# A change to a kernel

A Trainium2 kernel in raw Bass. Each change is traced through the code before it is run; then its result is given, and at the end why.

## The inputs

From the reference program:

~~~python
D_MODEL = 1024
BATCH = 1
SEQ = 128
DEPTH = 2
DEC_BATCH = 1
DEC_SEQ = 256
PAST_LEN = 128
GRID_W = 64
N_EVEN = (DEPTH + 1) // 2
N_ODD = DEPTH // 2
D_A = D_MODEL // 2
D_B = D_MODEL - D_A
A_HEADS = 4
A_DK = D_A // A_HEADS
A_DV = D_A // A_HEADS
B_HEADS = 8
B_DH = D_B // B_HEADS
NA_ROWS = 8
NA_COLS = 16
CHUNK = 32
Q_BLOCK = 128
CONV_W = 3
D_FF = ((8 * D_MODEL // 3 + 127) // 128) * 128
N_MOD = 9
AB_IN = 5 * D_A + 3 * D_B
EPS = 1e-6
LB_MAX = 1.0 - 1e-4
kernel_name = "hybrid_hgrn2_natten_shortconv_diffusion_step"
_drawn_inputs = setup_inputs
def setup_inputs(seed: int = 0) -> dict:
    key = jax.random.key(seed)
    ks = jax.random.split(key, 24)
    D = D_MODEL
    def nrm(k, shape, s):
        return jax.random.normal(k, shape, jnp.float32) * s
    return {
        'x_prompt': nrm(ks[0], (BATCH, SEQ, D), 1.0),
        'x_sample': nrm(ks[1], (DEC_BATCH, DEC_SEQ, D), 1.0),
        'c': nrm(ks[2], (DEC_BATCH, D), 1.0),
        'state_hgrn': nrm(ks[3], (DEC_BATCH, N_EVEN, 2, A_HEADS, A_DK, A_DV), 0.5),
        'cache_k': nrm(ks[4], (DEC_BATCH, N_EVEN, B_HEADS, PAST_LEN, B_DH), 1.0),
        'cache_v': nrm(ks[5], (DEC_BATCH, N_EVEN, B_HEADS, PAST_LEN, B_DH), 1.0),
        'c_ctx': nrm(ks[6], (D,), 1.0),
        'mod_w': nrm(ks[7], (DEPTH, D, N_MOD * D), D ** -0.5),
        'mod_b': nrm(ks[8], (DEPTH, N_MOD * D), 0.02),
        'norm_pre': 1.0 + nrm(ks[9], (DEPTH, 3, D), 0.02),
        'norm_post': 1.0 + nrm(ks[10], (DEPTH, 3, D), 0.02),
        'ffn_w_in': nrm(ks[11], (DEPTH, 2, D, 2 * D_FF), D ** -0.5),
        'ffn_w_out': nrm(ks[12], (DEPTH, 2, D_FF, D), D_FF ** -0.5),
        'ab_w_in': nrm(ks[13], (N_EVEN, D, AB_IN), D ** -0.5),
        'ab_w_out': nrm(ks[14], (N_EVEN, D_A + D_B, D), (D_A + D_B) ** -0.5),
        'a_lb': nrm(ks[15], (N_EVEN, 2, D_A), 1.0),
        'a_gnorm': 1.0 + nrm(ks[16], (N_EVEN, A_DV), 0.02),
        'b_rpb': nrm(ks[17], (N_EVEN, B_HEADS, 2 * NA_ROWS - 1, 2 * NA_COLS - 1), 0.1),
        'cv_w_in': nrm(ks[18], (N_ODD, D, 3 * D), D ** -0.5),
        'cv_conv': nrm(ks[19], (N_ODD, CONV_W, D), CONV_W ** -0.5),
        'cv_w_out': nrm(ks[20], (N_ODD, D, D), D ** -0.5),
    }
def setup_inputs(seed=0):
    import zlib
    import numpy as np
    out = dict(_drawn_inputs(seed))
    spreads = {}
    factors = {'norm_post': 2.95, 'a_gnorm': 4.979, 'b_rpb': 5.025}
    for name, (base, spread) in spreads.items():
        noise = np.random.default_rng([zlib.crc32(name.encode()), seed]).standard_normal(out[name].shape)
        drawn = base * np.exp(spread * noise) if base else spread * noise
        out[name] = __import__('jax').numpy.asarray(drawn.astype(out[name].dtype))
    for name, factor in factors.items():
        out[name] = (out[name] * factor).astype(out[name].dtype)
    return out
~~~

## The kernel

This version passes the check below. Parts that the changes do not touch are left out, as marked.

~~~python
from contextlib import ExitStack
import numpy as np
import concourse.bass as bass
from concourse import mybir
P = 128
D_MODEL, SEQ, DEC_SEQ, DEPTH = 1024, 128, 256, 2
NT = SEQ + DEC_SEQ
GROUPS = ((0, SEQ), (SEQ, NT))
KD = D_MODEL // P
D_FF = 2816
KF = D_FF // P
D_A = D_MODEL // 2
HEADS_A, HEADS_B, DH = 4, 8, 64
AB_IN = 8 * D_A
GRID_W, NA_COLS, NA_ROWS, ROWS = 64, 16, 8, DEC_SEQ // 64
RPB_W, RPB_H = 2 * NA_COLS - 1, 2 * NA_ROWS - 1
TOKS = NT // P
UNITS = HEADS_A * TOKS
EPS = 1e-6
LB_MAX = 1.0 - 1e-4
LEVELS = 7
PADDED = NT + 3
RING = 6
NEG = -1e30
# ... lines 25 to 27 left out
ALU = mybir.AluOpType
ACT = mybir.ActivationFunctionType
AX = mybir.AxisListType
PAR_MOD, PAR_PRE, PAR_POST, PAR_CONV, PAR_LB, PAR_GN, PAR_COND = 0, 144, 192, 240, 264, 272, 273
PAR_ROWS = 289
SUBLAYERS = (("ffn", 0), ("even", 0), ("ffn", 1), ("ffn", 2), ("odd", 0), ("ffn", 3))
HALF = (0.5, 1.0, 0.5, 0.5, 1.0, 0.5)
MIDDLE = ("modA", "modC", "modE", "modG", "modI")
BETWEEN = ("modB", "modD", "modF", "modH", "modJ")
MOD_GROUPS = {"mod0": 2, "modA": 1, "modB": 2, "modC": 6, "modD": 1, "modE": 1, "modF": 1, "modG": 1, "modH": 1,
              "modI": 1, "modJ": 1}
def first_group(st):
    names = list(MOD_GROUPS)
    return sum(MOD_GROUPS[n] for n in names[:names.index(st)])
MOD_BANK = [7 - g % 2 for g in range(18)]
MOD_BANK[5:11] = [3, 2, 3, 7, 2, 7]
def between(s):
    st = BETWEEN[s - 1]
    return [first_group(st) + n for n in range(MOD_GROUPS[st])] if s else []
# ... lines 47 to 62 left out
    return np.eye(P, dtype=np.float32), masks, window[order], flip
def plan():
    stages, slot, split, mod = {}, 0, 0, 0
    kinds = []
    def add(name, n, kind):
        nonlocal slot, split, mod
        stages[name] = dict(a=slot, m=split, q=mod, n=n)
        slot += n
        for _ in range(n):
            if kind == "split":
                split += 1
            else:
                mod += 1
            kinds.append((kind, split, mod))
    add("mod0", 4 * MOD_GROUPS["mod0"], "mod")
    for s, (kind, _) in enumerate(SUBLAYERS):
        add(f"in{s}", {"ffn": 22, "even": 16, "odd": 12}[kind], "split")
# ... lines 80 to 85 left out
def trunk(nc, x_prompt, x_sample, c, state_hgrn, cache_k, cache_v, c_ctx, mod_w, mod_b, norm_pre, norm_post,
          ffn_w_in, ffn_w_out, ab_w_in, ab_w_out, a_lb, a_gnorm, b_rpb, cv_w_in, cv_conv, cv_w_out,
          identity, level_masks, window_mask, flip_scaled,
          y_prompt, y_sample, state_new, cache_k_new, cache_v_new, upto=6):
    stages, kinds = plan()
    ctx = ExitStack()
    with ctx:
        def sb(name, shape, dt=F32):
            return ctx.enter_context(nc.sbuf_tensor(name, shape, dt))
        def sem(name):
            return ctx.enter_context(nc.semaphore(name))
        X = sb("X", [P, KD, NT])
        RAW = sb("RAW", [P, RING, 8, 256])
        WH = sb("WH", [P, 4, 8, P], F32R)
        WL = sb("WL", [P, 4, 8, P], F32R)
        TT = sb("TT", [P, 4, NT])
        SQ = sb("SQ", [P, 2, NT])
        ACC = sb("ACC", [P, NT])
        ROOT = sb("ROOT", [P, NT])
        RSTD = sb("RSTD", [P, NT])
        IDENT = sb("IDENT", [P, P])
        ONES = sb("ONES", [P, P])
        LMASK = sb("LMASK", [P, 2 * LEVELS, P // 2], I32)
        WINDOW = sb("WINDOW", [P, GRID_W])
        FLIP = sb("FLIP", [P, P])
        PAR = sb("PAR", [P, NT])
        COND = sb("COND", [P, KD, 32])
        ROWS = sb("ROWS", [P, 256])
        MOD = sb("MOD", [P, 144, 2])
        CA = sb("CA", [P, 6, KD, 2])
        CC = sb("CC", [P, 6, KD, 2])
        LBT = sb("LBT", [P, 4, 8])
        SMALL = sb("SMALL", [P, 3, 4])
        EPSC = sb("EPSC", [P, 1])
        with nc.sbuf_tensor("OUTF", [P, KD, NT], F32) as OUTF:
            pass
        HH = sb("HH", [P, KD, NT], F32R)
        HL = sb("HL", [P, KD, NT], F32R)
        MIX_WORDS = 17152
        with nc.sbuf_tensor("AH", [P, KF, NT], F32R) as AH:
            with nc.sbuf_tensor("AL", [P, KF, NT], F32R) as AL:
                pass
        MIX = sb("MIX", [P, MIX_WORDS])
        def mix(at, *shape):
            n = int(np.prod(shape))
            v = MIX[:, at:at + n]
            if len(shape) == 2:
                return v.rearrange("p (a b) -> p a b", a=shape[0])
            if len(shape) == 3:
                return v.rearrange("p (a b c) -> p a b c", a=shape[0], b=shape[1])
            return v
        W15 = 4 * NT
        BQ, BK, BV = mix(0, 4, NT), mix(W15, 4, NT), mix(2 * W15, TOKS, 512)
        BIAS = mix(3 * W15, 6, GRID_W)
        CKT, CV = mix(3 * W15 + 384, 4, P), mix(3 * W15 + 896, HEADS_B, DH)
        AT0 = 3 * W15 + 1408
        QF, KFW, FF, FB, KBW, V, G = (mix(AT0 + i * W15, 4, NT) for i in range(7))
        VT = mix(AT0 + 5 * W15, TOKS, 512)
        CKR = TT[:, :, :].rearrange("p a b -> p (a b)")[:, 0:512]
        QB = BK
        ATT = mix(2 * W15, UNITS, P)
        ST = mix(3 * W15 + 384, 8, P)
        OUTM = mix(AT0 + 2 * W15, KD, NT)
        KS = TT[:, :, :].rearrange("p a b -> p (a b)").rearrange("p (u t) -> p u t", u=UNITS)
        KTOK = TT[:, :, :].rearrange("p a b -> p (a b)")[:, 0:1024].rearrange("p (h j t) -> p h j t", h=2, j=4)
        KOUT = SQ[:, :, :].rearrange("p a b -> p (a b)")[:, 0:512]
        CB, CG = mix(0, KD, PADDED), mix(KD * PADDED, KD, PADDED)
        U = mix(2 * KD * PADDED, 2, PADDED)
        Y = mix((2 * KD + 2) * PADDED, PADDED)
        OUTC = mix((2 * KD + 3) * PADDED + 1, KD, NT)
        XS = mix(0, TOKS, D_MODEL)
        PS = TT[:, 0:1, :].rearrange("p a (t n) -> p (a t) n", t=3)
        bank = [ctx.enter_context(nc.psum_tensor(f"bank{i}", [P, 512], F32)) for i in range(8)]
        raw_landed = [sem(f"raw_landed{i}") for i in range(RING)]
        setup_landed = sem("setup_landed")
        x_landed = sem("x_landed")
        half_hi = sem("half_hi")
        half_ready = sem("half_ready")
        half_used = sem("half_used")
        mod_used = sem("mod_used")
        mod_rows = sem("mod_rows")
        mod_turned = sem("mod_turned")
        mod_cols = sem("mod_cols")
        coef_ready = sem("coef_ready")
        coef_step = sem("coef_step")
        tp_done = sem("tp_done")
        par_ready = sem("par_ready")
        cond_ready = sem("cond_ready")
        lb_step = sem("lb_step")
        const_set = sem("const_set")
        x_ready = sem("x_ready")
        xsq_done = sem("xsq_done")
        stat_done = sem("stat_done")
# ... lines 179 to 190 left out
        sq_added = sem("sq_added")
        delta = sem("delta")
        out_scaled = sem("out_scaled")
        proj_out = sem("proj_out")
# ... lines 195 to 212 left out
        def ring_at(st, j):
            return (stages[st]["a"] + j) % RING, (stages[st]["a"] + j) // RING
        def src_of(st, n):
            def cols(w, col, k0=0, k1=8):
                return w.rearrange("(k p) n -> p k n", p=P)[:, k0:k1, bass.ds(col, 256)]
# ... lines 218 to 222 left out
            if kind == "ffn":
                if st.startswith("in"):
                    return cols(ffn_w_in[f // 2, f % 2], (n // 2) * 256 + (n % 2) * D_FF), 8
                q, r = divmod(n, 3)
                return cols(ffn_w_out[f // 2, f % 2], q * 256, 8 * r, min(8 * r + 8, KF)), min(8, KF - 8 * r)
            if kind == "even":
                if st.startswith("in"):
# ... lines 230 to 232 left out
        AB_ORDER = [10, 11, 14, 15, 12, 13, 0, 1, 6, 7, 2, 3, 4, 5, 8, 9]
        def used(st, n, b):
            return 4 + 2 * (stages[st]["m"] + n) + b + 1
        def split_act(e, st, jj, nk, i=0):
# ... lines 237 to 240 left out
                def half(b=b):
                    if b == 0:
                        e.wait_ge(raw_landed[p], (i + uses + 1) * 16)
                    e.wait_ge(half_used, i * 12 + (2 * m + b + 1))
                    e.activation(WH[:, (2 * m + b) % 4, 0:nk, :], RAW[:, p, 0:nk, b * P:(b + 1) * P],
                                 ACT.Copy).then_inc(half_hi, 1)
                yield_b.append(half)
            return yield_b
        def split_dve(e, st, jj, nk, i=0):
            out = []
            p, _ = ring_at(st, jj)
            m = stages[st]["m"] + jj
            for b in range(2):
                def half(b=b):
                    k = (2 * m + b) % 4
                    e.wait_ge(half_hi, i * 12 + (2 * m + b + 1))
                    e.tensor_tensor(WL[:, k, 0:nk, :], RAW[:, p, 0:nk, b * P:(b + 1) * P],
                                    WH[:, k, 0:nk, :].bitcast(F32), ALU.subtract).then_inc(half_ready, 1)
                out.append(half)
            return out
        def out_nk(st, n):
            kind = SUBLAYERS[int(st[-1])][0]
            return min(8, KF - 8 * (n % 3)) if kind == "ffn" and st.startswith("out") else 8
        def ahead(e, split, s, part, n):
            st, n2 = f"{part}{s}", n + 2
            if n2 >= stages[st]["n"]:
                if part == "out" or SUBLAYERS[s][0] == "even":
                    return [lambda: None] * 2
                st, n2 = f"out{s}", n2 - stages[st]["n"]
            return split(e, st, n2, out_nk(st, n2))
        def ffn_pairs(e, body):
            body(0, 0)
            with e.Fori(0, 3) as i:
                for j in (2, 4, 6):
                    body(i, j)
            body(0, 20)
        def pe_half(e, st, jj, xh, xl, nk, out, first, last, i=0):
            H = 2 * stages[st]["m"] + jj
            e.wait_ge(half_ready, i * 12 + (H + 1))
            k = H % 4
            for kk in range(nk):
                e.matmul(out, WH[:, k, kk, :], xh(kk), start=(first and kk == 0), stop=False)
                e.matmul(out, WH[:, k, kk, :], xl(kk), start=False, stop=False)
                mm = e.matmul(out, WL[:, k, kk, :], xh(kk), start=False, stop=(last and kk == nk - 1))
            mm.then_inc(half_used, 1)
        def pe_four(e, st, outs, order, ready):
            H = 2 * stages[st]["m"]
# ... lines 288 to 297 left out
                        mm.then_inc(half_used, 1)
                yield
        def cols3(t):
            return t[:, 0:NT]
        hh = lambda kk: HH[:, kk, :]
        hl = lambda kk: HL[:, kk, :]
        def halves(t, b):
            return t.rearrange("p h n -> p (h n)").rearrange("p (m w i) -> p m w i", w=2, i=b)
        def total(t, b, side):
            v = halves(t, b)[:, :, side, 0:1]
            return v.broadcast_to([P, UNITS * P // (2 * b), b])
        PREP = 17
        block = ctx.enter_context(nc.Block())
        @block.sync
        def _(sp):
            xr = [x_prompt[0], x_sample[0, 0:P], x_sample[0, P:2 * P]]
            for t in range(TOKS):
                sp.dma_start(XS[:, t, :], xr[t]).then_inc(x_landed, 16)
            sp.dma_start(IDENT[:], identity).then_inc(setup_landed, 16)
            rows = [(PAR_MOD, mod_b.rearrange("l (t p) -> (l t) p", p=P)),
                    (PAR_PRE, norm_pre.rearrange("l j (t p) -> (l j t) p", p=P)),
                    (PAR_POST, norm_post.rearrange("l j (t p) -> (l j t) p", p=P)),
                    (PAR_CONV, cv_conv.rearrange("o w (t p) -> (o w t) p", p=P)),
                    (PAR_LB, a_lb.rearrange("o w (t p) -> (o w t) p", p=P)),
                    (PAR_GN, a_gnorm),
                    (PAR_COND, c_ctx.rearrange("(t p) -> t p", p=P)),
                    (PAR_COND + 8, c[0].rearrange("(t p) -> t p", p=P))]
            n_par = 0
            for r0, src in rows:
                done, n = 0, src.shape[0]
                while done < n:
                    tile, at = divmod(r0 + done, P)
                    k = min(n - done, P - at)
                    sp.dma_start(PS[at:at + k, tile, :], src[done:done + k, :]).then_inc(setup_landed, 16)
                    done += k
                    n_par += 1
            assert n_par == 10, n_par
            sp.dma_start(LMASK[:], level_masks).then_inc(setup_landed, 16)
            sp.dma_start(WINDOW[:], window_mask).then_inc(setup_landed, 16)
            sp.dma_start(FLIP[:], flip_scaled).then_inc(setup_landed, 16)
            def load(st, jj, src, nk, i=0):
                p, _ = ring_at(st, jj)
                return sp.dma_start(RAW[:, p, 0:nk, :], src).then_inc(raw_landed[p], 16)
            def wait_ring(g):
                if g >= RING:
                    kind, m, q = kinds[g - RING]
                    if kind == "split":
                        sp.wait_ge(half_ready, 2 * m)
                    else:
                        sp.wait_ge(mod_used, q)
            for st, d in stages.items():
                if not st.startswith("mod") and int(st[-1]) >= upto or st == BETWEEN[min(upto, 5) - 1] and upto < 6:
                    break
                if st.startswith("in") and SUBLAYERS[int(st[-1])][0] == "ffn":
                    for n in range(RING):
                        wait_ring(d["a"] + n)
                        load(st, n, *src_of(st, n))
                    w = ffn_w_in[SUBLAYERS[int(st[-1])][1] // 2, SUBLAYERS[int(st[-1])][1] % 2]
                    w = w.rearrange("(k p) n -> p k n", p=P)
                    with sp.Fori(0, 2) as i:
                        for j in range(RING):
                            sp.wait_ge(half_ready, i * 12 + 2 * (d["m"] + j + 1))
                            col = i * 768 + (768 + (j // 2) * 256 + (j % 2) * D_FF)
                            load(st, j, w[:, :, bass.ds(col, 256)], 8)
                    for n in range(18, 22):
                        wait_ring(d["a"] + n)
                        load(st, n, *src_of(st, n))
                else:
                    for n in range(d["n"]):
                        wait_ring(d["a"] + n)
                        load(st, n, *src_of(st, n))
        @block.gpsimd
        def _(pool):
            pool.memset(ONES[:], 1.0)
            pool.memset(COND[:], 0.0)
            pool.memset(EPSC[:], EPS).then_inc(const_set, 1)
            def first_splits(st):
                pool.wait_ge(half_ready, 2 * stages[st]["m"])
                for n in range(2):
                    for half in split_dve(pool, st, n, 8):
                        half()
            def scale_out(s, OUT):
                pool.wait_ge(rstd_done, 2 * s + 2)
                pool.wait_ge(out_done, 4 + 8 * (s + 1))
                for pp in (2, 3):
                    o = OUT[:, 2 * pp:2 * pp + 2, :]
                    pool.tensor_tensor(o, o, RSTD[:].rearrange("p (a n) -> p a n", a=1).broadcast_to([P, 2, NT]),
                                       ALU.mult).then_inc(out_scaled, 1)
            first_splits("in0")
            scale_out(0, OUTF)
            if upto < 2:
                return
            first_splits("in1")
            pool.wait_ge(setup_landed, 16 * 14)
            pool.wait_ge(h_ready, 16)
            pool.dma_start(CKR, cache_k[0, 0].rearrange("h t d -> t h d")).then_inc(ctx_landed, 16)
            pool.dma_start(CV, cache_v[0, 0].rearrange("h t d -> t h d")).then_inc(ctx_landed, 16)
            for h in range(HEADS_B):
                if h >= 1:
                    pool.wait_ge(s_mm, 3 * h)
                for j in range(2):
                    off = h * RPB_H * RPB_W + (5 - j) * RPB_W + NA_COLS - 1 - (GRID_W - 1)
                    pool.dma_start(BIAS[64 * j:64 * j + 64], bass.AP(
                        tensor=b_rpb.tensor, offset=b_rpb.offset + off,
                        ap=[[1, GRID_W], [RPB_W, 6], [1, GRID_W]])).then_inc(bias_landed, 16)
                pool.wait_ge(bias_landed, 32 * (h + 1))
                pool.tensor_tensor(BIAS, BIAS, WINDOW[:].rearrange("p (a b) -> p a b", a=1)
                                   .broadcast_to([P, 6, GRID_W]), ALU.add).then_inc(bias_ready, 1)
            pool.wait_ge(pv_done, 24)
            pool.dma_start(ST, state_hgrn[0, 0].rearrange("w h k v -> k (w h) v")).then_inc(state_landed, 16)
            pool.wait_ge(sig_done, 1)
            for h in range(HEADS_A):
                pool.tensor_scalar(KFW[:, h, :], KFW[:, h, :], LBT[:, 3, h:h + 1], None,
                                   ALU.mult).then_inc(k_scaled, 1)
            for lv in range(LEVELS):
                b = 1 << lv
                for w in range(2):
                    pool.wait_ge(lvl_mm, 2 * lv + w + 1)
                    if lv == 0:
                        pool.wait_ge(prep, PREP)
                    else:
                        pool.wait_ge(lvl_t, 2 * (lv - 1) + w + 1)
                    k = halves((KFW, KBW)[w], b)[:, :, w, :]
                    pool.tensor_tensor(k, k, total((FF, FB)[w], b, 1 - w), ALU.mult).then_inc(lvl_k, 1)
            first_splits("out1")
            for s in range(1, upto):
                scale_out(s, {"ffn": OUTF, "even": OUTM, "odd": OUTC}[SUBLAYERS[s][0]])
                if s + 1 < upto:
                    first_splits(f"in{s + 1}")
        @block.scalar
        def _(act):
            act.wait_ge(par_ready, 1)
            act.wait_ge(const_set, 1)
            act.activation(COND[:, :, 0:2], PAR[:, PAR_COND:PAR_COND + 16].rearrange("p (g k) -> p k g", g=2),
                           ACT.Silu).then_inc(cond_ready, 1)
            act.wait_ge(lb_step, 1)
            act.activation(LBT[:, 0, :], LBT[:, 1, :], ACT.Exp).then_inc(lb_step, 1)
            def mod_rows_out(g):
                B = bank[MOD_BANK[g]]
                act.wait_ge(mod_used, 4 * g + 4)
                if g >= 1:
                    act.wait_ge(mod_turned, g)
                act.activation(ROWS[:], B[:, 0:256], ACT.Copy).then_inc(mod_rows, 1)
            def mod_cols_out(g):
                B = bank[MOD_BANK[g]]
                act.wait_ge(mod_turned, g + 1)
                act.activation(MOD[:, 8 * g:8 * g + 8, :].rearrange("p t g -> p (t g)"), B[:, 0:16],
                               ACT.Copy).then_inc(mod_cols, 1)
            def root(src, n_in, when):
                act.wait_ge(*when)
                act.activation(ROOT[:], cols3(src), ACT.Sqrt, bias=EPSC[:, 0:1],
                               scale=1.0 / n_in).then_inc(root_done, 1)
            def pre(s):
                groups = between(s)
                for pp in range(4):
                    act.wait_ge(x_ready, 4 * s + pp + 1)
                    if pp >= 2:
                        act.wait_ge(stat_done, 5 * s + pp - 1)
                    act.activation(SQ[:] if pp % 2 == 0 else TT[:, 2:4, :], X[:, 2 * pp:2 * pp + 2, :],
                                   ACT.Square).then_inc(xsq_done, 1)
                    split_act(act, f"in{s}", pp // 2, 8)[pp % 2]()
                    if pp == 1 and len(groups) == 2:
                        mod_rows_out(groups[0])
                if s:
# ... lines 462 to 465 left out
                act.wait_ge(coef_ready, 3 * s + 2)
                for d in range(KD):
                    act.wait_ge(h_scaled, 8 * s + d + 1)
                    for g, (t0, t1) in enumerate(GROUPS):
# ... lines 470 to 472 left out
            def out_tile(s, OUT, st, n, b, d):
                act.wait_ge(half_used, used(st, n, b))
                if d >= 2:
                    act.wait_ge(sq_added, 8 * s + d - 1)
                act.activation(SQ[:, d % 2, :], cols3(bank[4 + d % 4]), ACT.Square).then_inc(out_sq, 1)
                if d == 0:
                    act.wait_ge(coef_ready, 3 * s + 3)
                for g, (t0, t1) in enumerate(GROUPS):
                    a = act.activation(OUT[:, d, t0:t1], bank[4 + d % 4][:, t0:t1], ACT.Copy,
                                       scale=CC[:, s, d, g:g + 1])
                a.then_inc(out_done, 1)
            def post(s):
                root(bank[0], D_MODEL, (stat_done, 5 * s + 5))
# ... lines 486 to 512 left out
            def even(s):
                def proj(tau):
                    part, q = divmod(AB_ORDER[tau // 2] * 2 + tau % 2, 4)
                    halves_ahead = ahead(act, split_act, s, "in", tau // 2)
                    if part in (3, 7):
# ... lines 518 to 592 left out
                def head_root(h):
                    act.wait_ge(o_stat, h + 1)
                    if h >= 1:
                        act.wait_ge(o_step, 3 * (h - 1) + 1)
                    act.activation(ROOT[:], cols3(bank[h]), ACT.Sqrt, bias=EPSC[:, 0:1],
                                   scale=1.0 / P).then_inc(o_root, 1)
# ... lines 599 to 659 left out
            for n in range(2 * TOKS):
# ... lines 661 to 663 left out
                act.dma_start([y_prompt[0][:, half], y_sample[0, 0:P, half], y_sample[0, P:2 * P, half]][t],
                              XS[:, t, half]).then_inc(y_stored, 16)
            act.wait_ge(y_stored, 32 * TOKS)
        @block.vector
        def _(dve):
            dve.sem_inc(gated, 2)
            dve.sem_inc(act_ready, 2)
            dve.wait_ge(tp_done, 1)
            dve.tensor_copy(PAR[:, 0:PAR_ROWS], bank[0][:, 0:PAR_ROWS]).then_inc(par_ready, 1)
            lb_in = PAR[:, PAR_LB:PAR_LB + 8]
# ... lines 674 to 681 left out
            dve.wait_ge(lb_step, 5)
            dve.tensor_scalar(LBT[:, 2, :], LBT[:, 3, :], 0.0, LB_MAX, ALU.max, ALU.min).then_inc(lb_step, 1)
            dve.wait_ge(lb_step, 6)
            dve.tensor_scalar(LBT[:, 3, :], LBT[:, 2, :], -1.0, 1.0, ALU.mult, ALU.add).then_inc(lb_step, 1)
            for d in range(KD):
                dve.wait_ge(tp_done, 2 + d)
                x = dve.tensor_copy(X[:, d, :], cols3(bank[1 + d % 4]))
                if d % 2:
                    x.then_inc(x_ready, 1)
                else:
                    x.then_inc(delta, 1)
            def coefficients(g):
                m = MOD[:, 8 * g:8 * g + 8, :]
# ... lines 695 to 709 left out
            def rstd(n):
                dve.wait_ge(root_done, n)
                dve.reciprocal(RSTD[:], ROOT[:]).then_inc(rstd_done, 1)
                dve.wait_ge(rstd_done, n)
# ... lines 714 to 720 left out
                def scaled(d):
                    if d >= 2:
                        dve.wait_ge(h_hi, 8 * s + d - 1)
                        dve.wait_ge(h_full, 8 * s + d - 1)
                    dve.tensor_tensor(TT[:, d % 2, :], X[:, d, :], RSTD[:], ALU.mult).then_inc(h_scaled, 1)
# ... lines 726 to 743 left out
            def add_square(s, d):
                dve.wait_ge(out_sq, 8 * s + d + 1)
                if d == 0:
                    dve.tensor_copy(ACC[:], SQ[:, 0, :]).then_inc(sq_added, 1)
                else:
                    dve.wait_ge(sq_added, 8 * s + d)
                    dve.tensor_tensor(ACC[:], ACC[:], SQ[:, d % 2, :], ALU.add).then_inc(sq_added, 1)
            def post(s, OUT):
                rstd(2 * s + 2)
                dve.wait_ge(out_done, 4 + 8 * (s + 1))
                for pp in range(4):
                    if pp >= 2:
                        dve.wait_ge(out_scaled, 2 * s + pp - 1)
                        dve.tensor_tensor(X[:, 2 * pp:2 * pp + 2, :], X[:, 2 * pp:2 * pp + 2, :],
                                          OUT[:, 2 * pp:2 * pp + 2, :], ALU.add).then_inc(x_ready, 1)
                        continue
                    if pp:
                        dve.wait_ge(x_ready, 4 * s + 4 + pp)
                    dve.tensor_tensor(TT[:, 0:2, :], OUT[:, 2 * pp:2 * pp + 2, :],
                                      RSTD[:].rearrange("p (a n) -> p a n", a=1).broadcast_to([P, 2, NT]),
                                      ALU.mult).then_inc(delta, 1)
                    dve.wait_ge(delta, 4 + 2 * s + pp + 1)
                    dve.tensor_tensor(X[:, 2 * pp:2 * pp + 2, :], X[:, 2 * pp:2 * pp + 2, :], TT[:, 0:2, :],
                                      ALU.add).then_inc(x_ready, 1)
            def ffn(s):
                f, st = SUBLAYERS[s][1], f"in{s}"
# ... lines 770 to 796 left out
            def even(s):
                def proj(tau):
                    halves_ahead = ahead(dve, split_dve, s, "in", tau // 2)
                    if AB_ORDER[tau // 2] // 2 not in (3, 7):
                        halves_ahead[tau % 2]()
                    elif tau % 2:
                        halves_ahead[0]()
                        halves_ahead[1]()
# ... lines 805 to 826 left out
                def tick(x):
                    x.then_inc(prep, 1)
                    n[0] += 1
                def gate(t, w, k=False):
                    for h in range(HEADS_A):
                        lb, one_less = LBT[:, 2, 4 * w + h:4 * w + h + 1], LBT[:, 3, 4 * w + h:4 * w + h + 1]
                        if k:
                            tick(dve.tensor_scalar(t[:, h, :], t[:, h, :], one_less, None, ALU.mult))
                        else:
                            tick(dve.tensor_scalar(t[:, h, :], t[:, h, :], one_less, lb, ALU.mult, ALU.add))
# ... lines 837 to 858 left out
                def silu_g():
                    dve.wait_ge(sig_done, 5)
                    dve.tensor_tensor(G, G, OUTF[:, 0:4, :], ALU.mult).then_inc(g_ready, 1)
                def cat_lo(ht):
                    dve.wait_ge(cat_hi, ht + 1)
                    dve.tensor_tensor(HL[:, 4 + ht, :], BQ[:, ht, :], HH[:, 4 + ht, :].bitcast(F32),
                                      ALU.subtract).then_inc(cat_ready, 1)
                meanwhile = [silu_g] + [lambda ht=ht: cat_lo(ht) for ht in range(4)]
                assert n[0] == PREP, n
                for lv in range(LEVELS):
                    b = 1 << lv
                    for w in range(2):
# ... lines 871 to 875 left out
                        for half in range(2):
                            if lv + w:
                                dve.wait_ge(lvl_out, 4 * lv + 2 * w + half - 1)
                            mask = LMASK[:, 2 * lv + w, :].rearrange("p (u m i) -> p u m i", u=1, i=b)
                            dve.copy_predicated(out[:, 6 * half:6 * half + 6],
                                                mask.broadcast_to([P, 6, P // (2 * b), b]),
# ... lines 882 to 899 left out
                for h in range(HEADS_A):
                    dve.wait_ge(st_mm, h + 1)
                    B = bank[3 + h % 2]
# ... lines 903 to 909 left out
                def head_lo(h):
                    dve.wait_ge(cat_hi, 4 + h + 1)
                    dve.tensor_tensor(HL[:, h, :], FF[:, h, :], HH[:, h, :].bitcast(F32),
                                      ALU.subtract).then_inc(cat_ready, 1)
                dve.wait_ge(g_ready, 1)
                for h in range(HEADS_A):
# ... lines 916 to 921 left out
                    dve.wait_ge(o_step, 3 * h + 2)
                    dve.scalar_tensor_tensor(FF[:, h, :], FF[:, h, :], PAR[:, PAR_GN:PAR_GN + 1], G[:, h, :],
                                             ALU.mult, ALU.mult).then_inc(o_step, 1)
                head_lo(HEADS_A - 1)
# ... lines 926 to 931 left out
            def odd(s):
                for t in (CB, CG, U):
                    for at in (0, SEQ + 1, PADDED - 1):
                        x = dve.memset(t[:, :, at:at + 1], 0.0)
                x.then_inc(pads_set, 1)
                dve.wait_ge(pads_set, 1)
                def conv_lo(d):
                    dve.wait_ge(cat_hi, 8 + d + 1)
                    dve.wait_ge(conv_done, d + 1)
                    for g, (t0, t1) in enumerate(GROUPS):
                        x = dve.tensor_tensor(HL[:, d, t0:t1], CG[:, d, t0 + 1 + g:t1 + 1 + g],
                                              HH[:, d, t0:t1].bitcast(F32), ALU.subtract)
                    x.then_inc(cat_ready, 1)
                for tau in range(24):
# ... lines 946 to 967 left out
                    n = PADDED - 2
                    taps = [PAR[:, PAR_CONV + 8 * w + d:PAR_CONV + 8 * w + d + 1] for w in range(3)]
                    y = Y[:, 0:n]
                    dve.tensor_scalar(y, U[:, d % 2, 1:1 + n], taps[1], None, ALU.mult).then_inc(conv_step, 1)
# ... lines 972 to 977 left out
                    dve.tensor_tensor(CG[:, d, 1:1 + n], y, CB[:, d, 1:1 + n], ALU.mult).then_inc(conv_done, 1)
                for d in range(5, KD):
                    conv_lo(d)
                coefficients(first_group(MIDDLE[s]))
# ... lines 982 to 987 left out
            coefficients(1)
            pre(0)
            for s in range(upto):
                kind = SUBLAYERS[s][0]
                {"ffn": ffn, "even": even, "odd": odd}[kind](s)
                post(s, {"ffn": OUTF, "even": OUTM, "odd": OUTC}[kind])
                if s < upto - 1:
                    pre(s + 1)
            for n in range(2 * TOKS):
                b, t = divmod(n, TOKS)
                dve.wait_ge(tp_done, 9 + n + 1)
                dve.tensor_copy(XS[:, t, b * 512:(b + 1) * 512], bank[n % 4 + 4][:]).then_inc(y_copied, 1)
        @block.tensor
        def _(pe):
            pe.sem_inc(half_used, 4)
            pe.wait_ge(setup_landed, 16 * 14)
            for t in range(3):
                n = min(P, PAR_ROWS - t * P)
                mm = pe.transpose(bank[0][:, t * P:t * P + n], PS[0:n, t, :], IDENT[0:n, 0:n])
            mm.then_inc(tp_done, 1)
            pe.wait_ge(x_landed, 48)
            for d in range(KD):
                if d >= 4:
                    pe.wait_ge(delta, (d - 4) // 2 + 1) if d % 2 == 0 else pe.wait_ge(x_ready, (d - 4) // 2 + 1)
                for t in range(TOKS):
                    mm = pe.transpose(bank[1 + d % 4][:, t * P:(t + 1) * P], XS[:, t, d * P:(d + 1) * P], IDENT[:])
                mm.then_inc(tp_done, 1)
            def mod_pair(st, n):
                k = 4 * first_group(st) + n
                g, q = divmod(k, 4)
                (p0, uses0), (p1, uses1) = ring_at(st, n), ring_at(st, n + 1)
                if q == 0 and g >= 2:
                    pe.wait_ge(mod_cols, g - 1)
                pe.wait_ge(raw_landed[p0], 16 * (uses0 + 1))
                pe.wait_ge(raw_landed[p1], 16 * (uses1 + 1))
                at = (q // 2) * P
                for kk in range(KD):
                    for strip in range(4):
                        half = slice((strip % 2) * P, (strip % 2) * P + P)
                        mm = pe.matmul(bank[MOD_BANK[g]][32 * strip:32 * strip + 32, at:at + P], COND[:, kk, :],
                                       RAW[:, (p0, p1)[strip // 2], kk, half], start=(kk == 0), stop=(kk == KD - 1))
                mm.then_inc(mod_used, 2)
            def mod_turn(g):
                pick = IDENT[:].rearrange("p (q r) -> p q r", r=32)[:, :, 0:2]
                B = bank[MOD_BANK[g]]
                pe.wait_ge(mod_rows, g + 1)
                for h in range(2):
                    mm = pe.matmul(B[:, 8 * h:8 * h + 8].rearrange("p (q g) -> p q g", g=2),
                                   ROWS[:, h * P:(h + 1) * P], pick, start=True, stop=True)
                mm.then_inc(mod_turned, 1)
            def mod_stage(st):
                g0 = first_group(st)
                for n in range(0, stages[st]["n"], 2):
                    mod_pair(st, n)
                    if n >= 4 and n % 4 == 2:
                        mod_turn(g0 + n // 4 - 1)
                mod_turn(g0 + stages[st]["n"] // 4 - 1)
            def pre_stats(s):
                pe.wait_ge(const_set, 1)
                for pp in range(4):
                    pe.wait_ge(xsq_done, 4 * s + pp + 1)
                    for b in range(2):
                        src = SQ[:, b, :] if pp % 2 == 0 else TT[:, 2 + b, :]
                        mm = pe.matmul(cols3(bank[1]), ONES[:], src, start=(pp + b == 0), stop=(pp == 3 and b == 1))
                    mm.then_inc(stat_done, 1)
            def first_four(s):
                for _ in pe_four(pe, f"in{s}", [cols3(bank[b]) for b in range(4)], range(KD),
                                 lambda kk: pe.wait_ge(h_ready, 8 * s + kk + 1)):
                    pass
            def post_stats(s):
                pe.wait_ge(sq_added, 8 * s + 8)
                pe.matmul(cols3(bank[0]), ONES[:], ACC[:], start=True, stop=True).then_inc(stat_done, 1)
            def ffn(s):
# ... lines 1061 to 1075 left out
                if s < 5:
                    mod_stage(MIDDLE[s])
                pe.wait_ge(mod_cols, first_group(BETWEEN[s]) if s < 5 else 18)
                st = f"out{s}"
                def quarter_pair(i):
                    for j in range(6):
                        r = j % 3
                        for b in range(2):
                            t = 2 * (j // 3) + b
                            if r == 0:
                                pe.wait_ge(out_done, i * 4 + (8 * s + t + 1))
                            if b == 0:
                                pe.wait_ge(act_ready, 2 + 22 * f + min(8 * r + 8, KF))
                            pe_half(pe, st, 2 * j + b, lambda kk: AH[:, 8 * r + kk, :],
                                    lambda kk: AL[:, 8 * r + kk, :], out_nk(st, j), cols3(bank[4 + t]),
                                    r == 0, r == 2, i)
                with pe.Fori(0, 2) as i:
                    quarter_pair(i)
            def out_four(s, order, ready):
                pe.wait_ge(mod_cols, first_group(BETWEEN[s]))
                pe.wait_ge(out_done, 8 * s + 4)
                return pe_four(pe, f"out{s}", [cols3(bank[4 + b]) for b in range(4)], order, ready)
            def out_small(s):
                for n in range(2, 4):
                    for b in range(2):
                        d = 2 * n + b
                        pe.wait_ge(out_done, 8 * s + d + 1)
                        pe_half(pe, f"out{s}", d, hh, hl, 8, cols3(bank[4 + d % 4]), True, True)
            def even(s):
                def proj(tau):
# ... lines 1106 to 1112 left out
                    H = 2 * (stages[f"in{s}"]["m"] + j)
                    k = H % 4
                    pe.wait_ge(half_ready, H + 2)
                    for t in ((0, 1), (2,))[tau % 2]:
                        out = bank[tau % 4][:, (t % 2) * 256:(t % 2) * 256 + 256].rearrange("p (b n) -> p b n", b=2)
                        tok = slice(t * P, (t + 1) * P)
                        for kk in range(KD):
                            pe.matmul(out, HH[:, kk, tok], WH[:, k:k + 2, kk, :], start=(kk == 0), stop=False)
                            pe.matmul(out, HL[:, kk, tok], WH[:, k:k + 2, kk, :], start=False, stop=False)
                            mm = pe.matmul(out, HH[:, kk, tok], WL[:, k:k + 2, kk, :], start=False,
                                           stop=(kk == KD - 1))
                    if tau % 2:
                        mm.then_inc(half_used, 2)
# ... lines 1126 to 1129 left out
                for ht in range(4):
                    mm = pe.transpose(bank[6][:, ht * P:(ht + 1) * P], CKR[:, ht * P:(ht + 1) * P], IDENT[:])
                mm.then_inc(ctx_turned, 1)
                pe.wait_ge(proj_out, 12)
# ... lines 1134 to 1136 left out
                def fill(count):
                    for _ in range(count):
                        n = filled[0]
                        filled[0] += 2
                        mod_pair("modC", n)
                        if n % 4 == 2 and n // 4 not in (0, 3):
                            mod_turn(g0 + n // 4 - 1)
                for step in range(24 + 3):
                    u = step
                    if u < 24:
                        h, i = divmod(u, 3)
                        ht, pb = h // 2, DH * (h % 2)
                        S = bank[4 + u % 2]
# ... lines 1150 to 1154 left out
                        else:
# ... lines 1156 to 1158 left out
                            pe.matmul(S[:, 0:DEC_SEQ], q, BK[pb:pb + DH, ht, SEQ:NT], start=True, stop=False)
                            pe.matmul(S[:, 0:DEC_SEQ], FLIP[:], BIAS.rearrange("p a b -> p (a b)")
                                      [:, x0:x0 + DEC_SEQ], start=False, stop=True)
                            mm = pe.matmul(S[:, DEC_SEQ:NT], q, CKT[pb:pb + DH, ht, :], start=True, stop=True)
                        mm.then_inc(s_mm, 1)
                    u = step - 2
                    if 0 <= u < 24:
# ... lines 1166 to 1168 left out
                        for t in range(1 if u % 3 == 0 else 3):
                            mm = pe.transpose(bank[6][:, t * P:(t + 1) * P], TT[:, u % 4, t * P:(t + 1) * P], IDENT[:])
                        mm.then_inc(p_turned, 1)
                    u = step - 3
                    if 0 <= u < 24:
                        h, i = divmod(u, 3)
                        pb = DH * (h % 2)
                        out = bank[7][pb:pb + DH, i * P:(i + 1) * P]
                        pe.wait_ge(p_copied, u + 1)
                        if u % 6 == 0 and u:
                            pe.wait_ge(ob_done, u // 6)
                        vals = [BV[:, 0, h * DH:(h + 1) * DH]] if i == 0 else \
# ... lines 1181 to 1190 left out
                for ht in range(4):
                    mm = pe.transpose(bank[6][:, ht * P:(ht + 1) * P], BK[:, ht, 0:P], IDENT[:])
                mm.then_inc(kout_turned, 1)
                def unit(t, u):
                    return t[:, u // TOKS, (u % TOKS) * P:(u % TOKS + 1) * P]
                fill(2)
                pe.wait_ge(mod_cols, g0 + 2)
# ... lines 1198 to 1205 left out
                for lv in range(LEVELS):
                    b = 1 << lv
                    for w in range(2):
# ... lines 1209 to 1220 left out
                        mm.then_inc(lvl_mm, 1)
                        fill(1 if lv < 6 and w == 0 else 0)
                assert filled[0] == stages["modC"]["n"]
                mod_turn(g0 + 5)
                pe.wait_ge(lvl_k, 2 * LEVELS)
                pe.wait_ge(lvl_out, 4 * LEVELS)
                for h in range(HEADS_A + 1):
                    if h < HEADS_A:
                        if h >= 1:
                            pe.wait_ge(k_copied, h)
                        for j, (k, blk) in enumerate(((KFW, 0), (KFW, 1), (KBW, 0), (KBW, 2))):
                            mm = pe.transpose(bank[5][:, j * P:(j + 1) * P], k[:, h, blk * P:(blk + 1) * P], IDENT[:])
                        mm.then_inc(k_turned, 1)
                    g = h - 1
# ... lines 1235 to 1243 left out
                def head_stat(h):
                    pe.wait_ge(o_copied, h + 1)
                    pe.matmul(cols3(bank[h]), ONES[:], SQ[:, h % 2, :], start=True, stop=True).then_inc(o_stat, 1)
                for h in range(HEADS_A):
                    pe.wait_ge(st_ready, 4 * h + 4)
                    O = bank[h]
                    for t in range(TOKS):
                        out = O[:, t * P:(t + 1) * P]
                        terms = [(VT[:, t, h * P:(h + 1) * P], ATT[:, TOKS * h + t, :])]
                        if t > 0:
                            first = (ST[:, h, :], KFW[:, h, P:2 * P])
# ... lines 1255 to 1262 left out
                def cat_wait(kk):
                    pe.wait_ge(cat_ready, kk - 4 + 1 if kk >= 4 else 4 + kk + 1)
# ... lines 1265 to 1270 left out
            def odd(s):
                first_four(s)
                for tau in range(4, 24):
                    if tau >= 20:
                        pe.wait_ge(conv_step, 4 * (tau - 20) + 1)
                    elif tau >= 4:
                        pe.wait_ge(proj_out, 32 + tau - 3)
                    pe_half(pe, f"in{s}", tau, hh, hl, 8, cols3(bank[tau % 4]), True, True)
                mod_stage(MIDDLE[s])
                for _ in out_four(s, range(KD), lambda kk: pe.wait_ge(cat_ready, 8 + kk + 1)):
                    pass
                out_small(s)
            pe.sem_inc(silu_done, 2)
            pe.sem_inc(out_done, 4)
            pe.wait_ge(cond_ready, 1)
            pe.wait_ge(x_ready, 4)
            mod_stage("mod0")
            pre_stats(0)
            for s in range(upto):
                {"ffn": ffn, "even": even, "odd": odd}[SUBLAYERS[s][0]](s)
                post_stats(s)
                if s < upto - 1:
                    pe.wait_ge(out_done, 4 + 8 * (s + 1))
                    groups = between(s + 1)
                    for n in range(0, 4 * len(groups), 2):
                        mod_pair(BETWEEN[s], n)
                    for g in groups[:-1]:
                        mod_turn(g)
                    pre_stats(s + 1)
                    mod_turn(groups[-1])
            for b in range(2):
                pe.wait_ge(x_ready, 4 * upto + 2 + 2 * b)
                for t in range(TOKS):
                    n = TOKS * b + t
                    if n >= 4:
                        pe.wait_ge(y_copied, n - 3)
                    for d in range(4):
                        mm = pe.transpose(bank[n % 4 + 4][:, d * P:(d + 1) * P],
                                          X[:, 4 * b + d, t * P:(t + 1) * P], IDENT[:])
                    mm.then_inc(tp_done, 1)
_INS = ['x_prompt', 'x_sample', 'c', 'state_hgrn', 'cache_k', 'cache_v', 'c_ctx', 'mod_w', 'mod_b', 'norm_pre',
        'norm_post', 'ffn_w_in', 'ffn_w_out', 'ab_w_in', 'ab_w_out', 'a_lb', 'a_gnorm', 'b_rpb', 'cv_w_in',
        'cv_conv', 'cv_w_out']
_OUTS = [(1, 128, 1024), (1, 256, 1024), (1, 1, 2, 4, 128, 128), (1, 1, 8, 128, 64), (1, 1, 8, 128, 64)]
def kernel(**inputs):
# ... lines 1316 to 1319 left out
    given = {name: np.ascontiguousarray(inputs[name]) for name in _INS}
    given |= dict(zip(("identity", "level_masks", "window_mask", "flip_scaled"), constants()))
    for name, a in given.items():
        arrays[f"in_{name}"] = a
        args.append(nc.dram_tensor(f"in_{name}", a.shape, mybir.dt.from_np(a.dtype), kind="ExternalInput").ap())
    for i, shape in enumerate(_OUTS):
        args.append(nc.dram_tensor(f"out_{i}", shape, F32, kind="ExternalOutput").ap())
# ... lines 1327 to 1330 left out
~~~

## The check

Each version is built for the chip and then run in the instruction-level simulator with its race detector on. The run must end, and the outputs must be finite and agree with the reference within bounds. A version can fail by a data race, a semaphore race, a deadlock, NaN or inf, wrong values, a read of memory that it has not written, or a refusal by the build. The simulator fills memory that was never written with NaN and refuses most reads of bytes that still belong to an earlier tile.

## Change 1, to the kernel above

~~~diff
--- before.py
+++ after.py
@@ -159,6 +159,7 @@
         raw_landed = [sem(f"raw_landed{i}") for i in range(RING)]
         setup_landed = sem("setup_landed")
         x_landed = sem("x_landed")
+        masks_landed = sem("masks_landed")
         half_hi = sem("half_hi")
         half_ready = sem("half_ready")
         half_used = sem("half_used")
@@ -310,31 +311,6 @@
         block = ctx.enter_context(nc.Block())
         @block.sync
         def _(sp):
-            xr = [x_prompt[0], x_sample[0, 0:P], x_sample[0, P:2 * P]]
-            for t in range(TOKS):
-                sp.dma_start(XS[:, t, :], xr[t]).then_inc(x_landed, 16)
-            sp.dma_start(IDENT[:], identity).then_inc(setup_landed, 16)
-            rows = [(PAR_MOD, mod_b.rearrange("l (t p) -> (l t) p", p=P)),
-                    (PAR_PRE, norm_pre.rearrange("l j (t p) -> (l j t) p", p=P)),
-                    (PAR_POST, norm_post.rearrange("l j (t p) -> (l j t) p", p=P)),
-                    (PAR_CONV, cv_conv.rearrange("o w (t p) -> (o w t) p", p=P)),
-                    (PAR_LB, a_lb.rearrange("o w (t p) -> (o w t) p", p=P)),
-                    (PAR_GN, a_gnorm),
-                    (PAR_COND, c_ctx.rearrange("(t p) -> t p", p=P)),
-                    (PAR_COND + 8, c[0].rearrange("(t p) -> t p", p=P))]
-            n_par = 0
-            for r0, src in rows:
-                done, n = 0, src.shape[0]
-                while done < n:
-                    tile, at = divmod(r0 + done, P)
-                    k = min(n - done, P - at)
-                    sp.dma_start(PS[at:at + k, tile, :], src[done:done + k, :]).then_inc(setup_landed, 16)
-                    done += k
-                    n_par += 1
-            assert n_par == 10, n_par
-            sp.dma_start(LMASK[:], level_masks).then_inc(setup_landed, 16)
-            sp.dma_start(WINDOW[:], window_mask).then_inc(setup_landed, 16)
-            sp.dma_start(FLIP[:], flip_scaled).then_inc(setup_landed, 16)
             def load(st, jj, src, nk, i=0):
                 p, _ = ring_at(st, jj)
                 return sp.dma_start(RAW[:, p, 0:nk, :], src).then_inc(raw_landed[p], 16)
@@ -371,6 +347,9 @@
             pool.memset(ONES[:], 1.0)
             pool.memset(COND[:], 0.0)
             pool.memset(EPSC[:], EPS).then_inc(const_set, 1)
+            pool.dma_start(LMASK[:], level_masks).then_inc(masks_landed, 16)
+            pool.dma_start(WINDOW[:], window_mask).then_inc(masks_landed, 16)
+            pool.dma_start(FLIP[:], flip_scaled).then_inc(masks_landed, 16)
             def first_splits(st):
                 pool.wait_ge(half_ready, 2 * stages[st]["m"])
                 for n in range(2):
@@ -388,7 +367,7 @@
             if upto < 2:
                 return
             first_splits("in1")
-            pool.wait_ge(setup_landed, 16 * 14)
+            pool.wait_ge(masks_landed, 16 * 3)
             pool.wait_ge(h_ready, 16)
             pool.dma_start(CKR, cache_k[0, 0].rearrange("h t d -> t h d")).then_inc(ctx_landed, 16)
             pool.dma_start(CV, cache_v[0, 0].rearrange("h t d -> t h d")).then_inc(ctx_landed, 16)
@@ -426,6 +405,28 @@
                     first_splits(f"in{s + 1}")
         @block.scalar
         def _(act):
+            act.dma_start(IDENT[:], identity).then_inc(setup_landed, 16)
+            rows = [(PAR_MOD, mod_b.rearrange("l (t p) -> (l t) p", p=P)),
+                    (PAR_PRE, norm_pre.rearrange("l j (t p) -> (l j t) p", p=P)),
+                    (PAR_POST, norm_post.rearrange("l j (t p) -> (l j t) p", p=P)),
+                    (PAR_CONV, cv_conv.rearrange("o w (t p) -> (o w t) p", p=P)),
+                    (PAR_LB, a_lb.rearrange("o w (t p) -> (o w t) p", p=P)),
+                    (PAR_GN, a_gnorm),
+                    (PAR_COND, c_ctx.rearrange("(t p) -> t p", p=P)),
+                    (PAR_COND + 8, c[0].rearrange("(t p) -> t p", p=P))]
+            n_par = 0
+            for r0, src in rows:
+                done, n = 0, src.shape[0]
+                while done < n:
+                    tile, at = divmod(r0 + done, P)
+                    k = min(n - done, P - at)
+                    act.dma_start(PS[at:at + k, tile, :], src[done:done + k, :]).then_inc(setup_landed, 16)
+                    done += k
+                    n_par += 1
+            assert n_par == 10, n_par
+            xr = [x_prompt[0], x_sample[0, 0:P], x_sample[0, P:2 * P]]
+            for t in range(TOKS):
+                act.dma_start(XS[:, t, :], xr[t]).then_inc(x_landed, 16)
             act.wait_ge(par_ready, 1)
             act.wait_ge(const_set, 1)
             act.activation(COND[:, :, 0:2], PAR[:, PAR_COND:PAR_COND + 16].rearrange("p (g k) -> p k g", g=2),
@@ -1000,18 +1001,11 @@
         @block.tensor
         def _(pe):
             pe.sem_inc(half_used, 4)
-            pe.wait_ge(setup_landed, 16 * 14)
+            pe.wait_ge(setup_landed, 16 * 11)
             for t in range(3):
                 n = min(P, PAR_ROWS - t * P)
                 mm = pe.transpose(bank[0][:, t * P:t * P + n], PS[0:n, t, :], IDENT[0:n, 0:n])
             mm.then_inc(tp_done, 1)
-            pe.wait_ge(x_landed, 48)
-            for d in range(KD):
-                if d >= 4:
-                    pe.wait_ge(delta, (d - 4) // 2 + 1) if d % 2 == 0 else pe.wait_ge(x_ready, (d - 4) // 2 + 1)
-                for t in range(TOKS):
-                    mm = pe.transpose(bank[1 + d % 4][:, t * P:(t + 1) * P], XS[:, t, d * P:(d + 1) * P], IDENT[:])
-                mm.then_inc(tp_done, 1)
             def mod_pair(st, n):
                 k = 4 * first_group(st) + n
                 g, q = divmod(k, 4)
@@ -1035,10 +1029,20 @@
                     mm = pe.matmul(B[:, 8 * h:8 * h + 8].rearrange("p (q g) -> p q g", g=2),
                                    ROWS[:, h * P:(h + 1) * P], pick, start=True, stop=True)
                 mm.then_inc(mod_turned, 1)
+            def x_turned():
+                pe.wait_ge(x_landed, 48)
+                for d in range(KD):
+                    if d >= 4:
+                        pe.wait_ge(delta, (d - 4) // 2 + 1) if d % 2 == 0 else pe.wait_ge(x_ready, (d - 4) // 2 + 1)
+                    for t in range(TOKS):
+                        mm = pe.transpose(bank[1 + d % 4][:, t * P:(t + 1) * P], XS[:, t, d * P:(d + 1) * P], IDENT[:])
+                    mm.then_inc(tp_done, 1)
             def mod_stage(st):
                 g0 = first_group(st)
                 for n in range(0, stages[st]["n"], 2):
                     mod_pair(st, n)
+                    if st == "mod0" and n == 2:
+                        x_turned()
                     if n >= 4 and n % 4 == 2:
                         mod_turn(g0 + n // 4 - 1)
                 mod_turn(g0 + stages[st]["n"] // 4 - 1)
@@ -1283,7 +1287,6 @@
             pe.sem_inc(silu_done, 2)
             pe.sem_inc(out_done, 4)
             pe.wait_ge(cond_ready, 1)
-            pe.wait_ge(x_ready, 4)
             mod_stage("mod0")
             pre_stats(0)
             for s in range(upto):
~~~

### Trace

1. The diff, hunk by hunk.
 - A new semaphore, `masks_landed`.
 - SP loses the loads of `XS`, `IDENT`, the ten parameter pieces into `PS`, `LMASK`, `WINDOW` and `FLIP`.
 - Pool issues `LMASK`, `WINDOW` and `FLIP` on `masks_landed`, and its wait becomes `masks_landed >= 48` instead of `setup_landed >= 224`.
 - ACT issues `IDENT` and the parameter pieces on `setup_landed`, then `XS` on `x_landed`, before its first wait.
 - PE waits for `setup_landed >= 176`. The transposes of `XS` into banks 1 to 4 move into `x_turned()`, called in `mod_stage("mod0")` after the pair n = 2.
 - PE loses `pe.wait_ge(x_ready, 4)` before `mod_stage("mod0")`.

2. Counts. `setup_landed` gets `IDENT` plus ten pieces, 11 DMAs, and 11 * 16 = 176 is the full sum, so every piece has landed. `masks_landed` gets three DMAs, 48, again the full sum. `x_landed` keeps three, 48. The ten pieces agree with `assert n_par == 10`. Waiting for the full total of several DMAs on one semaphore is safe, since each contributes exactly 16.

3. Are the new issuers legal? The Trainium skill's page on DMA lets SP, ACT and Pool all issue plain copies; only a transpose is barred from Pool. These copies keep the dtypes that they had on SP, so no cast is introduced. `LMASK`, `WINDOW` and `FLIP` are dedicated buffers with no earlier writer. One more semaphore is a small growth.

4. Who orders the masks for PE and DVE, now that PE's first wait no longer covers them? `FLIP` is read beside `BIAS` in the score matmul. Pool's `bias_ready` increment follows `pool.wait_ge(masks_landed, 16 * 3)`. PE's wait on `bias_ready` would be in left-out lines 1156-1158, so it is not visible, but those matmuls read `BIAS`, which Pool rewrites per head. `LMASK` is first read by DVE at level 0, after PE has run all scores and level matmuls. The waits themselves are partly left out. Nothing printed contradicts the order.

5. Could the new start deadlock? ACT issues its DMAs without waiting. PE does the three `PS` transposes and increments `tp_done` to 1; DVE copies `PAR` and raises `par_ready`; ACT writes `COND` and raises `cond_ready`. PE then enters mod0. Its stage has eight slots, so n runs 0, 2, 4, 6. Slots 0 to 5 load with no ring wait; slot 6 needs `mod_used >= 1` and slot 7 needs 2, both met after pair 0. After pair 2, `mod_used` is 4 and `x_turned` starts.

6. Inside `x_turned`: d = 0 to 3 fill banks 1 to 4 and raise `tp_done` to 5. At d = 4 PE waits `delta >= 1` (copy of d = 0), at d = 5 `x_ready >= 1` (d = 1), at d = 6 `delta >= 2` (d = 2), at d = 7 `x_ready >= 2` (d = 3). DVE waits `tp_done >= 2 + d`, the same sequence as before. DVE's `LBT` chain needs only ACT's `Exp`, which precedes ACT's module work. No cycle appears.

7. Banks for mod0: `MOD_BANK[0]` = 7 and `MOD_BANK[1]` = 6. ACT may read bank 7 after `mod_used >= 4` while PE writes banks 1 to 4 and then 6. `mod_turn(0)` rewrites bank 7 only after `mod_rows >= 1`. DVE reads banks 1 to 4. There is no overlap among these.

8. Does the move of `XS` or `PS` expose memory? `XS` is in `MIX`; all its reads are on PE before the ffn of s = 0. `PS` is in `TT[:, 0:1]`, read before `tp_done` 1. ACT's early writes in `pre(0)` go to `SQ` and `TT[:, 2:4]`. These are clear.

9. What did the removed `pe.wait_ge(x_ready, 4)` hold? Its value 4 means that DVE had finished the copy of d = 7, hence also those of d = 4 to 6, which read banks 1 to 4 for the second time. The next PE writer of those banks is `pre_stats(0)`: `pe.matmul(cols3(bank[1]), ONES[:], src, start=(pp + b == 0), ...)`. Bank 1 is where d = 4 was transposed (1 + 4 % 4 = 1).

10. Does something else order DVE's read of bank 1 at d = 4 before that matmul? Within `x_turned` the last waits are `delta >= 2` and `x_ready >= 2`, covering d = 2 and d = 3. The copy of d = 4 is delta's third increment, and nothing there waits for 3. Pairs 4 and 6 wait on `raw_landed`, fed by SP, whose ring waits in mod0 are `mod_used` only. `mod_turn(0)` and `mod_turn(1)` wait on `mod_rows`, which ACT gives after `mod_used` and `mod_turned`. None of those rests on DVE's later copies.

11. In `pre_stats(0)` PE waits `const_set >= 1` and then, for pp = 0, `xsq_done >= 1`. ACT's first Square comes after `act.wait_ge(x_ready, 4 * s + pp + 1)`, that is `x_ready >= 1`, which is DVE's copy of d = 1. So the start matmul is ordered after d = 1 and not after d = 4. The pp = 2 wait, `x_ready >= 3`, would cover d = 4, but the first write to bank 1 has already been issued at pp = 0. ACT's exact sequence before `pre(0)` is left out, so a wait there cannot be ruled out, though none is printed.

12. Consequence: a TensorE write and a VectorE read of bank 1, all quadrants, columns 0 to 383, without an order. The Trainium skill's page on PSUM says two engines on one bank and quadrant must be semaphore-guarded. In time, two module pairs and their turns normally separate them, so the values would probably be right; a detector that goes by semaphore order would still flag it.

13. Banks 2, 3 and 4 for the same fault: `first_four(0)` writes banks 0 to 3 after `h_ready`, which depends on normalised X and so on all copies. Bank 4 is next used by later work behind that. Only bank 1 is open.

14. Weighing: loads, counts, start-up waits and module banks hold. The one fault found is the dropped `x_ready >= 4`, which leaves `pre_stats(0)`'s first write to bank 1 unordered with DVE's copy of d = 4. It is by order rather than by likely timing, so a pass remains possible if the left-out ACT lines or the detector's treatment of already-reached counts cover it. The forecast is a data race on PSUM bank 1.

Verdict before the run: it fails with a data race (chance of passing: 32 in 100).

### Result

The version failed with a data race.

~~~text
PsumBankConflict: PSUM bank conflict (core 0): PE WRITE(bank1) and the earlier DVE READ(bank1) both use PSUM bank 1, partitions 0-31, and nothing orders them: the earlier instruction is DVE instruction #12 and engine PE is only synchronized with DVE instructions through #11.
Prior Instruction I-3064 : DVE TensorCopy wait:S[tp_done]>=6 out=[dt.float32@X_set+1536:[[3072, 128], [1, 384]]] in=[dt.float32@bank1_set:[[512, 128], [1, 384]]]  update:S[delta]++1
Current Instruction I-5736 :  PE Matmult wait:S[xsq_done]>=1 out=[dt.float32@bank1_set:[[512, 128], [1, 384]]] in=[dt.float32@SQ_set:[[768, 128], [1, 384]], dt.float32@ONES_set:[[128, 128], [1, 128]]] start_tensor_calc=True stop_tensor_calc=False tile_size=(128, 128) tile_position=(0, 0) 
~~~

## Trying a fix

Steps 9 to 11 found this fault: DVE #12 is the d = 4 copy behind `tp_done >= 6`, and PE's matmul behind `xsq_done >= 1` knows DVE only through #11. The wait `x_ready >= 4` must return, but only before `pre_stats(0)`, leaving mod0 free.

~~~diff
--- before.py
+++ after.py
@@ -1289,4 +1289,5 @@
             pe.wait_ge(cond_ready, 1)
             mod_stage("mod0")
+            pe.wait_ge(x_ready, 4)
             pre_stats(0)
             for s in range(upto):
~~~

The fourth `x_ready` increment comes from DVE's d = 7 copy, so it follows all reads of banks 1 to 4. All eight transpose groups are issued inside mod0 before the new wait, so DVE can reach that increment without PE passing it. No count or space changes. The remaining risk is a second race that the first message hid, likely one resting on left-out waits for the masks. Chance of passing: 90 in 100.

The patched version passed the check.

The run confirms that `pe.wait_ge(x_ready, 4)` before `pre_stats(0)` orders the pair, though the patched version was not run on a chip. It is a cure. The try's "must return" is too strong: `delta` >= 3 would cover the reported read. The chosen count also makes the first statistics matmul wait for the copies of d = 5 to 7. The forecast's second race, a guess at left-out mask waits, did not appear. No run tested the moved loads alone.

## Why change 1 failed

The rule comes from the message ("nothing orders them") and from the Trainium skill's PSUM page: guard by bank and quadrant, because the hardware does not arbitrate. Before the change, `pe.wait_ge(x_ready, 4)` ahead of `mod_stage("mod0")` protected these lines. On a chip the hazard is real, but module pairs 4 and 6 stand between the transposes and the matmul, so an actual overlap is a matter of timing (not run).

The trace in hindsight. Steps 9 to 11 decided it, and the message bears them out.

Step 8 is false in "all its reads are on PE before the ffn of s = 0": at the end ACT's `act.dma_start` also reads `XS[:, t, half]` to store the outputs. It did not affect the finding. Step 4 goes too far in "after PE has run all scores and level matmuls": DVE reads `LMASK` at every level, and nothing printed puts the matmuls of levels 1 to 6 before its read at level 0. That did not affect the finding either.

Steps 4 and 11 leaned on left-out lines. The result settles step 11's doubt: no unseen ACT wait orders d = 4. The patched version keeps the changed load counts and the mask loads on Pool, and it passes the check with them; no run tested those hunks alone. Step 12's timing remark was not run.

To carry over. When a wait is removed, or work is moved across it, find which accesses of each PSUM bank by another engine it covered, and check that some chain of waits, on any semaphore, still puts them before the next access to the same bank and quadrant.
